# A change to a kernel

A Trainium2 kernel in raw Bass. Each change is traced through the code before it is run; then its result is given, and at the end why.

## The inputs

From the reference program:

~~~python
D_MODEL = 2048
BATCH = 1
SEQ = 256
DEPTH = 1
HEAD_DIM = 128
N_MIX_HEADS = D_MODEL // HEAD_DIM
A_HEADS = N_MIX_HEADS // 4
B_HEADS = (N_MIX_HEADS - A_HEADS) // 2
C_HEADS = N_MIX_HEADS - A_HEADS - B_HEADS
A_DK = HEAD_DIM
A_DV = HEAD_DIM
A_W = A_HEADS * A_DK
B_W = B_HEADS * HEAD_DIM
C_W = C_HEADS * HEAD_DIM
MIX_W = A_W + B_W + C_W
IN_SPLITS = [A_W, A_W, A_W, A_W, B_W, B_W, B_W, B_HEADS, C_W, C_W, C_W]
IN_COLS = sum(IN_SPLITS)
A_CHUNK = 64
B_Q_BLOCK = 128
C_BLOCK = 256
C_TOPK = 3
C_Q_BLOCK = 64
D_FF = 5632
CONV_W = 3
PLE_DIM = 256
EPS = 1e-6
TINY = 1e-30
NEG = -1e30
MIX_WIDTH = D_MODEL
ATTN_HEAD_DIM = 64
ATTN_WIDTH = MIX_WIDTH // 2
ATTN_HEADS = ATTN_WIDTH // ATTN_HEAD_DIM
DILATION_PATTERNS = ((128, 1), (512, 4), (2048, 16))
QBLK = 128
GLA_WIDTH = MIX_WIDTH - ATTN_WIDTH
GLA_HEADS = 4
GLA_KEY_WIDTH = GLA_WIDTH // 2
GLA_HEAD_DK = GLA_KEY_WIDTH // GLA_HEADS
GLA_HEAD_DV = GLA_WIDTH // GLA_HEADS
GLA_GATE_RANK = 16
GLA_GATE_TAU = 16.0
def setup_inputs(seed=0):
    out = dict(first_inputs(seed))
    for name, value in second_inputs(seed + 1).items():
        if name != "x":
            out[name + "_2"] = value
    return out
def setup_inputs(seed=0):
    import zlib
    import numpy as np
    out = dict(_drawn_inputs(seed))
    spreads = {}
    factors = {'attn_norm': 3.324,
     'fox_bf': 3.708,
     'hgrn_onorm': 7.82,
     'fox_qnorm': 8.0,
     'fox_knorm': 8.0,
     'moba_qnorm': 8.0,
     'moba_knorm': 8.0,
     'ffn_norm': 3.572,
     'conv_b': 8.0,
     'ple_norm': 200.0,
     'attn_norm_w_2': 4.369,
     'rel_bias_table_2': 13.458,
     'gla_gate_b_fwd_2': 6.519,
     'gla_gate_b_bwd_2': 6.834,
     'gla_norm_w_2': 22.958,
     'ffn_norm_w_2': 15.415,
     'final_norm_w_2': 22.344}
    for name, (base, spread) in spreads.items():
        noise = np.random.default_rng([zlib.crc32(name.encode()), seed]).standard_normal(out[name].shape)
        drawn = base * np.exp(spread * noise) if base else spread * noise
        out[name] = __import__('jax').numpy.asarray(drawn.astype(out[name].dtype))
    for name, factor in factors.items():
        out[name] = (out[name] * factor).astype(out[name].dtype)
    return out
~~~

## The kernel

This version passes the check below. Parts that the changes do not touch are left out, as marked.

~~~python
from contextlib import ExitStack
from math import log
import numpy as np
import concourse.bass as bass
from concourse import mybir
ALU = mybir.AluOpType
ACT = mybir.ActivationFunctionType
F32 = mybir.dt.float32
F32R = mybir.dt.float32r
I8 = mybir.dt.int8
AX_X = mybir.AxisListType.X
P = 128
T = 256
TB = T // P
D = 2048
KT = D // P
FF = 5632
W = 512
NG = FF // W
FT = W // P
EPS = 1e-6
NEG = -1e30
FAR = -1e34
LN_TINY = log(1e-30)
RAW = 4
SPL = 6
AHEAD = 5
HEADS_B = HEADS_C = 6
HEADS_2 = 16
LEVELS = (1, 2, 4, 8, 16, 32, 64)
GRP = 24
BUCKETS = 32
GRW = (1024 + 32) // 3
ZR = 7
ND = 2 * T - 1
# ... lines 36 to 46 left out
    masks = np.zeros((P, 15, P), np.float32)
    masks[:, 0] = i == j
    for n, size in enumerate(LEVELS):
# ... lines 50 to 64 left out
    def __init__(self, weight, col, width, kts, per=2, row0=0, source="x"):
        self.weight, self.col, self.width, self.kts, self.per = weight, col, width, kts, per
        self.row0, self.source = row0, source
        self.chunks = len(kts) // per
# ... lines 69 to 89 left out
def build(nc, g, out, const_f, const_m, hot):
# ... lines 91 to 94 left out
    def lay(panels):
        nonlocal n, q
        begin = n
        for p in panels:
            for j in range(p.chunks):
                straight[n] = (p, q, j)
                n += 1
            ends[n - 1] = q
            q += 1
        return begin, n
# ... lines 105 to 109 left out
    PLE, PLE_END = lay(ple)
    PLE_Q = straight[PLE][1]
    IN2, IN2_END = lay(second)
# ... lines 113 to 117 left out
    TOTAL = n
# ... lines 119 to 123 left out
    VEC_DMAS = 21
    bias_rows = nc.dram_tensor("bias_rows", [HEADS_2, 512], F32, kind="Internal").ap()
    with ExitStack() as ctx:
        def sb(name, shape, dt=F32, stack=ctx):
            return stack.enter_context(nc.sbuf_tensor(name, shape, dt))
        def sem(name):
            return ctx.enter_context(nc.semaphore(name))
        acc = ctx.enter_context(nc.psum_tensor("acc", [P, 4, 512], F32))
        mb = ctx.enter_context(nc.psum_tensor("mb", [P, 4, 512], F32))
# ... lines 133 to 140 left out
        masks = sb("masks", [P, 15, P], I8)
        NV = 5 * KT + 1 + 4 + 8 + 8
        vecs = sb("vecs", [P, NV])
        NORM = [vecs[:, KT * j:KT * (j + 1)] for j in range(5)]
# ... lines 145 to 192 left out
        with ExitStack() as s3:
            tail2 = sb("tail2", [P, TB, 32], F32, s3)
            reg2 = sb("reg2", [P, 12, 1024], F32, s3)
            Z = sb("Z", [P, ZR, 384], F32, s3)
# ... lines 197 to 243 left out
        ohi_ready, olo_ready = sem("ohi_ready"), sem("olo_ready")
        fin_in, fin_done, out_stored = sem("fin_in"), sem("fin_done"), sem("out_stored")
        act_link, dve_link, pool_link = sem("act_link"), sem("dve_link"), sem("pool_link")
        HG = dict(turn_q=8, turn_f=16, levels=22, forget=55, make_o=57)
        PREP1 = {4: 60, 5: 62, 7: 64, 8: 72, 10: 88, 11: 96, 13: 112, 14: 120}
        HEAD1 = [69, 72, 77, 80, 83, 86, 101, 104, 107, 125, 128, 131]
        b = IN2
        PREP2 = {7: b + 84, 8: b + 85, 10: b + 105, 11: b + 106}
        HEAD2 = [b + 87 + 2 * i for i in range(8)] + [b + 108 + 2 * i for i in range(8)]
        OSPLIT = {IN1_END - 8 + s: [s] for s in range(6)} | {OUT1 + 22: [6, 7]}
        OSPLIT |= {IN2_END - 4 + s: [4 + s] for s in range(4)} | {OUT2 + 1: [0, 1], OUT2 + 22: [2, 3]}
        OSPLIT_ORDER = [s for n in sorted(OSPLIT) for s in OSPLIT[n]]
        TAIL1, TAIL2 = FFN1 + 16 + (NG - 1) * GRP, FFN2 + 16 + (NG - 1) * GRP
        TURN = [(-2, 0, 0), (-1, 0, 1), (0, 0, 2), (2, 0, 3)]
# ... lines 258 to 260 left out
        TURN += [(OUT2 + 26, 4, 0), (OUT2 + 30, 4, 2), (FFN2, 4, 1), (FFN2 + 1, 4, 3)]
        LEVELS1 = [(0, hp, lv) for hp in range(2) for lv in range(8)]
        LEVELS2 = [(d, hp, lv) for d in range(2) for hp in range(2) for lv in range(8)]
        VEC = 11
        def level_slot(block, j):
            return HG["levels"] + 2 * j if block == 0 else IN2 + 26 + 3 * j // 2
        def split_slot(k):
            at = TURN[k][0]
            return at + (at >= 0 and at not in (0, 2, FFN1, PLE, IN2, FFN2, FFN2 + 1))
        def chunk_of(value, i):
            return value if i is None else i * GRP + value
        def grown(value, i, step):
            return value if i is None else i * step + value
        def wait_panel(eng, q):
            eng.wait_ge(panel_out[q % 2], q // 2 + 1)
        def wait_h(eng, i, d):
            if i == 0:
                eng.wait_ge(x_in[d], 16)
            elif i == 3:
                eng.wait_ge(ple_added, d + 1)
            else:
                wait_panel(eng, {1: OUT1_Q + 4, 2: FFN1_Q + 6 * NG - 4, 4: OUT2_Q + 4, 5: FFN2_Q + 6 * NG - 4}[i] + d)
        def turned_before(i, pair):
            at = [(j, d) for _, j, d in TURN].index((i, pair // 2))
            return 2 * at + pair % 2 + 1
        def norm_of(q):
            return 0 if q < OUT1_Q else 1 if q < PLE_Q else 2 if q < IN2_Q else 3 if q < OUT2_Q else 4
        def cut(buf, slot, per, width):
            return buf[:, slot, 0:per * width].rearrange("p (k n) -> p k n", k=per)
        def shape_of(n):
            if n in straight:
                return straight[n][0].per, straight[n][0].width
            return 2, W
        def panel_in(t, q):
            return acc[:, 2 * (q % 2) + t, :]
        def region(q):
            j = q if q < IN2_Q else q - IN2_Q
            if q < IN2_Q:
                r = a_reg[:, j, :] if j < 4 else bc_reg[:, j - 4, :]
            else:
                r = reg2[:, max(j - 1, 0), :]
            wide = 384 if q < IN2_Q and j >= 4 else W
            return r.rearrange("p (t n) -> p t n", t=TB), r.rearrange("p (k t) -> p k t", t=T), wide // P
        def o_turned_at(kt, block):
            if block == 0:
                if kt < 4:
                    return a_reg[:, 3, T * kt:T * kt + T]
                hh = kt - 4
                base = 3 * (1 - hh // 3) if hh < HEADS_B else 3 * (hh // 3)
                return bc_reg[:, base, T * (hh % 3):T * (hh % 3) + T]
            if kt >= 8:
                return reg2[:, 4 + (kt - 8) // 4, T * (kt % 4):T * (kt % 4) + T]
            return reg2[:, 6 + 3 * (kt // 4), T * (kt % 4):T * (kt % 4) + T]
        def head(u):
            if u < 12:
                base, s = 6 * (u // 6) + 3 * (u % 6 // 3), T * (u % 3)
                v = bc_reg[:, base + 2, :].rearrange("p (t n) -> p t n", t=TB)[:, :, P * (u % 3):P * (u % 3) + P]
                return bc_reg[:, base, s:s + T], bc_reg[:, base + 1, s:s + T], v, bc_reg[:, base, s:s + T], P
            e = u - 12
            base, s, lo = 6 + 3 * (e // 8), T * (e % 8 // 2), 64 * (e % 2)
            v = reg2[:, base + 2, :].rearrange("p (t n) -> p t n", t=TB)[:, :, 64 * (e % 8):64 * (e % 8) + 64]
            q = reg2[lo:lo + 64, base, s:s + T]
            return q, reg2[lo:lo + 64, base + 1, s:s + T], v, q, 64
        LOGITS = [((0, 128), (128, 256)), ((0, 256), (256, 256))]
        block = ctx.enter_context(nc.Block())
        @block.sync
        def _(sp):
            sp.dma_start(cf[:, :], const_f[:, 0:3 * P]).then_inc(const_in, 16)
            def load_x(d):
                sp.dma_start(h[:, :, W * d:W * d + W], x_d[:, :, W * d:W * d + W]).then_inc(x_in[d], 16)
            def load(n, base, i, src, per, width):
                if i is not None or base >= RAW:
                    sp.wait_ge(lo_ready, n - (RAW - 1))
                sp.dma_start(cut(raw, base % RAW, per, width),
                             src.rearrange("(k p) n -> p k n", p=P)).then_inc(raw_in[base % RAW], 16)
            def load_small():
                rows = []
# ... lines 338 to 345 left out
                for to, src in rows:
                    sp.dma_start(to, src.rearrange("a (k p) -> (a k) p", p=P)).then_inc(vec_in, 16)
                taps = g["conv_w"].rearrange("a c (f p) -> (a c f) p", p=P)
                sp.dma_start(stage[0:88, 1, :], taps[0:88, :]).then_inc(vec_in, 16)
                sp.dma_start(stage[0:44, 2, :], taps[88:132, :]).then_inc(vec_in, 16)
                sp.dma_start(stage[44:88, 2, :], g["conv_b"].rearrange("a (f p) -> (a f) p", p=P)).then_inc(vec_in, 16)
                sp.dma_start(fbias, g["fox_bf"].to_broadcast([P, HEADS_B])).then_inc(vec_in, 16)
                sp.dma_start(causal[:, :], const_f[:, 3 * P:3 * P + 384]).then_inc(vec_in, 16)
                sp.dma_start(alibi[:, :], const_f[:, 3 * P + 384:3 * P + 768]).then_inc(vec_in, 16)
# ... lines 355 to 358 left out
            def load_straight(a, z):
                for n in range(a, z):
                    p, _, j = straight[n]
                    rows = p.kts[j * p.per] * P
                    load(n, n, None, wd[p.weight][rows:rows + p.per * P, p.col:p.col + p.width], p.per, p.width)
# ... lines 364 to 402 left out
        def _(pool):
            links = [0]
            def link(ins):
                links[0] += 1
                ins.then_inc(pool_link, 1)
                pool.wait_ge(pool_link, links[0])
# ... lines 409 to 413 left out
            pool.memset(AT1[:, :, :, :], 0.0).then_inc(at_zero, 1)
            def inverse_root(to, sums, count, done):
                link(pool.tensor_scalar(to, sums, 1.0 / count, EPS, ALU.mult, ALU.add))
                pool.tensor_tensor(to, to, small[:, 0:1].to_broadcast([P, to.shape[1]]), ALU.pow).then_inc(done, 1)
            def norm(i):
                pool.wait_ge(squares_summed, i + 1)
                inverse_root(rstd[i], rstd[i], D, rstd_ready)
            def load_bias(e):
                pool.dma_start(Z[:, e % ZR, :], bass.AP(bias_rows.tensor, 512 * e, [[1, P], [1, 384]])).then_inc(z_in[e % ZR], 16)
# ... lines 423 to 444 left out
        def _(pe):
            def turn(out, in_):
                return pe.transpose(out, in_, ident)
            def multiply(n, base, i, per, width, kts, hi, lo, pair, first, last):
                pe.wait_ge(lo_ready, n + 1)
                wh, wl = cut(w_hi, base % SPL, per, width), cut(w_lo, base % SPL, per, width)
                for k in range(per):
                    for t in range(TB):
                        to = acc[:, 2 * pair + t, 0:width]
                        s = slice(P * t, P * t + P)
                        for m, (xx, ww) in enumerate(((hi, wh), (hi, wl), (lo, wh))):
                            mm = pe.matmul(to, xx[:, kts[k], s], ww[:, k, :], start=first and k == 0 and m == 0,
                                           stop=last and k == per - 1 and m == 2)
                mm.then_inc(mm_done, 1)
            def turn_h(k):
                _, i, d = TURN[k]
                wait_h(pe, i, d)
                if k >= 2:
                    pe.wait_ge(xlo_ready, 2 * (k - 1))
                for m in range(4):
                    for t in range(TB):
                        c = P * (4 * d + m)
                        mm = turn(mb[:, 2 * (k % 2) + m // 2, T * (m % 2) + P * t:T * (m % 2) + P * t + P],
                                  h[:, t, c:c + P])
                    if m % 2:
                        mm.then_inc(h_turned, 1)
            def turn_panel(src, banks, tiles, done):
                for k in range(tiles):
                    for t in range(TB):
                        at = T * k + P * t
                        mm = turn(mb[:, banks + at // 512, at % 512:at % 512 + P], src[:, t, P * k:P * k + P])
                mm.then_inc(done, 1)
            def pair_levels(block, j):
                steps = LEVELS1 if block == 0 else LEVELS2
                d, hp, lv = steps[j]
                k = j + (16 if block else 0)
                X = (X1 if block == 0 else X2)[:, k % 2, :].rearrange("p (h t) -> p h t", h=2)
                pe.wait_ge(x_out, k + 1)
                if j >= 2:
                    pe.wait_ge(pair_kept, (17 if block else 0) + j)
                for e in range(2):
                    if lv == 7:
                        ks, qs = (0, P) if d == 0 else (P, 0)
                        mm = pe.matmul(mb[:, k % 2, P * e:P * e + P], X[:, e, ks:ks + P], X[:, e, qs:qs + P],
                                       start=True, stop=True)
                    else:
                        for t in range(TB):
                            s = slice(P * t, P * t + P)
                            mm = pe.matmul(mb[:, k % 2, 256 * e + P * t:256 * e + P * t + P], X[:, e, s], X[:, e, s],
                                           start=True, stop=True)
                mm.then_inc(pair_made, 1)
            def diagonal(block):
                q, k = (a_reg[:, 0, :], a_reg[:, 1, :]) if block == 0 else (reg2[:, 0, :], reg2[:, 1, :])
                for e in range(4):
                    for t in range(TB):
                        s = slice(T * e + P * t, T * e + P * t + P)
                        to = mb[:, 2 + e // 2, 256 * (e % 2) + P * t:256 * (e % 2) + P * t + P]
                        for again in range(block + 1):
                            mm = pe.matmul(to, k[:, s], q[:, s], start=again == 0, stop=again == block)
                mm.then_inc(pair_made, 1)
            def make_o(block):
                AT = AT1 if block == 0 else AT2
                dv = P if block == 0 else T
                pe.wait_ge(pair_kept, 17 if block == 0 else 50)
                for t in range(TB):
                    for e in range(4):
                        to = mb[:, t, P * e:P * e + P] if block == 0 else mb[:, 2 * t + e // 2, T * (e % 2):T * (e % 2) + T]
                        srcs = [s for s in range(TB) if block == 1 or s <= t]
                        for s in srcs:
                            if block == 0:
                                v = a_reg[:, 2, :].rearrange("p (t n) -> p t n", t=TB)[:, s, P * e:P * e + P]
                            else:
                                v = reg2[:, 2 + e // 2, :].rearrange("p (t n) -> p t n", t=TB)[:, s, T * (e % 2):T * (e % 2) + T]
                            mm = pe.matmul(to, AT[:, e, s, P * t:P * t + P], v, start=s == srcs[0], stop=s == srcs[-1])
                mm.then_inc(o_made, 1)
            def scores(u):
                q, k, _, _, rows = head(u)
                to = mb[:, u % 2, :]
                if u >= 2:
                    pe.wait_ge(logits_out, u - 1)
                fox = u < HEADS_B
                fh = (u + 3) % HEADS_B
                second = u >= 12
                for t, (c, keys) in enumerate(LOGITS[second]):
                    mm = pe.matmul(to[:, c:c + keys], q[:, P * t:P * t + P], k[:, 0:keys], start=True, stop=not fox)
                    if fox:
                        for s in range(t + 1):
                            row = nlf[:, s, fh:fh + 1].to_broadcast([P, P])
                            if s < t:
                                pe.matmul(to[:, c + P:c + 2 * P], row, ones, start=False, stop=False)
                            mm = pe.matmul(to[:, c + P * s:c + P * s + P], row, upto, start=False, stop=s == t)
                return mm
            def turn_probs(u):
                second = u >= 12
                L = (L2 if second else L1)[:, u % 2, :]
                pe.wait_ge(probs_out, u + 1)
                if u >= 2:
                    pe.wait_ge(head_out, u - 1)
                to = mb[:, 2 + u % 2, :]
                if second:
                    spots = [(0, 0), (P, T), (T, P), (T + P, T + P)]
                else:
                    spots = [(0, 0), (P, P), (2 * P, T)]
                for src, dst in spots:
                    mm = turn(to[:, dst:dst + P], L[:, src:src + P])
                mm.then_inc(probs_turned, 1)
            def head_values(u):
                _, _, v, _, rows = head(u)
                second = u >= 12
                WT = (WT2 if second else WT1)[:, u % 2, :]
                lo = 64 * (u % 2) if second else 0
                to = mb[lo:lo + rows, 2 + u % 2, :]
                pe.wait_ge(probs_kept, u + 1)
                pe.matmul(to[:, 0:T], v[:, 0, :], WT[:, 0:T], start=True, stop=False)
                if second:
                    mm = pe.matmul(to[:, 0:T], v[:, 1, :], WT[:, T:2 * T], start=False, stop=True)
                else:
                    mm = pe.matmul(to[:, P:T], v[:, 1, :], WT[:, T:T + P], start=False, stop=True)
                mm.then_inc(head_made, 1)
            def head_steps(n, slots, u0):
                for i, s in enumerate(slots):
# ... lines 566 to 578 left out
                        if u == 20:
                            pe.wait_ge(prep_out, 12)
                        scores(u).then_inc(scores_made, 1)
                    if n == s + 2:
                        turn_probs(u)
                    if n == s + 3:
                        head_values(u)
            def beside(n):
                if n == VEC:
                    pe.wait_ge(vec_in, 16 * VEC_DMAS)
                    pe.wait_ge(dq_out, 1)
                    for k, (s, rows) in enumerate(((0, NV), (1, 88), (2, 88))):
                        mm = pe.transpose(mb[:, 0, P * k:P * k + rows], stage[0:rows, s, :], ident[0:rows, 0:rows])
                    mm.then_inc(vec_turned, 1)
                    pe.matmul(mb[0:HEADS_2, 1, :], table[:, :], hot_sb[:, :], start=True, stop=True).then_inc(rows_made, 1)
                if n == HG["forget"] + 3:
                    pe.wait_ge(forget_out, 1)
                    pe.matmul(mb[:, 3, 0:6], upto, lf[:, 0, :], start=True, stop=True)
                    pe.matmul(mb[:, 3, 6:12], ones, lf[:, 0, :], start=True, stop=False)
                    pe.matmul(mb[:, 3, 6:12], upto, lf[:, 1, :], start=False, stop=True).then_inc(fcum_made, 1)
                if n == HG["turn_q"]:
                    wait_panel(pe, 0)
                    turn_panel(region(0)[0], 0, 4, dq_turned)
                if n == HG["turn_f"]:
                    wait_panel(pe, 1)
                    turn_panel(region(1)[0], 2, 4, dk_turned)
                if n == HG["levels"] - 1:
                    pe.wait_ge(dk_out, 1)
                    pe.wait_ge(rows_out, 1)
                    diagonal(0)
                for j in range(len(LEVELS1)):
                    if n == level_slot(0, j) + 2:
                        pair_levels(0, j)
                if n == HG["make_o"]:
                    make_o(0)
                if n == HG["make_o"] + 4:
                    pe.wait_ge(o_scaled, 1)
                    pe.wait_ge(fcum_out, 1)
# ... lines 617 to 626 left out
                if n == IN2 + 16:
                    wait_panel(pe, IN2_Q + 1)
                    pe.wait_ge(dq_out, 2)
                    for d in range(2):
                        for t in range(TB):
                            mm = turn(mb[0:16, 0, T * d + P * t:T * d + P * t + P], tail2[:, t, 16 * d:16 * d + 16])
                    mm.then_inc(lr_turned, 1)
                if n == IN2 + 18:
                    pe.wait_ge(lr_out, 1)
                    pe.wait_ge(gate_w_in, 32)
                    for d in range(2):
                        for e in range(4):
                            mm = pe.matmul(mb[:, 2 * d + e // 2, T * (e % 2):T * (e % 2) + T],
                                           gate_w[:, d, P * e:P * e + P], lr_t[:, d, :], start=True, stop=True)
                    mm.then_inc(gates_made, 1)
                if n == IN2 + 8:
                    wait_panel(pe, IN2_Q)
                    turn_panel(region(IN2_Q)[0], 0, 4, dq_turned)
                if n == IN2 + 24:
                    wait_panel(pe, IN2_Q + 2)
                    pe.wait_ge(gates_out, 2)
                    turn_panel(region(IN2_Q + 2)[0], 2, 4, dk_turned)
                if n == IN2 + 25:
                    pe.wait_ge(dk_out, 2)
                    pe.wait_ge(dq_out, 2)
                    diagonal(1)
                for j in range(len(LEVELS2)):
                    if n == level_slot(1, j) + 2:
                        pair_levels(1, j)
                if n == IN2 + 77:
                    make_o(1)
                if n == IN2 + 82:
                    pe.wait_ge(o_scaled, 3)
                    src = reg2[:, 0:2, :].rearrange("p r n -> p (r n)").rearrange("p (t n) -> p t n", t=TB)
                    turn_panel(src, 0, 8, o_turned)
                for j, (panel, s) in enumerate(PREP2.items()):
                    if n == s:
                        pe.wait_ge(panel_out[(IN2_Q + panel) % 2], (IN2_Q + panel) // 2 + 1)
# ... lines 665 to 668 left out
                        turn_panel(region(IN2_Q + panel)[0], 2 * (j % 2), 4, prep_turned)
                head_steps(n, HEAD2, 12)
                for k, (at, _, _) in enumerate(TURN):
                    if n == at:
# ... lines 673 to 749 left out
        def _(act):
            links = [0]
            def link(ins):
                links[0] += 1
                ins.then_inc(act_link, 1)
                act.wait_ge(act_link, links[0])
            def split_hi(n, base, i, per, width):
                act.wait_ge(raw_in[base % RAW], grown(16 * (base // RAW + 1), i, 16 * GRP // RAW))
                if i is not None or base >= SPL:
                    act.wait_ge(mm_done, n - (SPL - 1))
                act.activation(cut(w_hi, base % SPL, per, width), cut(raw, base % RAW, per, width),
                               ACT.Copy).then_inc(hi_ready, 1)
            def copy_panel(q, to, func=ACT.Copy, scaled=True, rest=None):
                width = to.shape[2]
                if scaled:
                    act.wait_ge(rstd_ready, norm_of(q) + 1)
                for t in range(TB):
                    scale = rstd[norm_of(q)][:, t:t + 1] if scaled else 1.0
                    ins = act.activation(to[:, t, :], panel_in(t, q)[:, 0:width], func, scale=scale)
                    if rest is not None:
                        ins = act.activation(rest[:, t, :], panel_in(t, q)[:, width:width + rest.shape[2]], func,
                                             scale=scale)
                ins.then_inc(panel_out[q % 2], 1)
            squares = [0]
            def square(i, d):
                wait_h(act, i, d)
                for t in range(TB):
                    if squares[0]:
                        act.wait_ge(squares_out, squares[0])
                    act.activation(junk[:, :], h[:, t, W * d:W * d + W], ACT.Square,
                                   accum_out=sums[:, i % 2, t, d:d + 1]).then_inc(squares_out, 1)
                    squares[0] += 1
# ... lines 782 to 794 left out
            def square_o(block):
                act.wait_ge(pair_made, 17 if block == 0 else 50)
                dv, o_psum = (P, mb[:, 0:2, :]) if block == 0 else (T, mb[:, :, :])
                o_flat = o_psum.rearrange("p a n -> p (a n)")
                X = (X1 if block == 0 else X2)[:, :, :].rearrange("p a n -> p (a n)")
                for g8 in range(8):
                    if g8 >= 4 and dv == T:
                        act.wait_ge(osq_out, 8 + g8 - 3)
                    act.activation(X[:, dv * g8 % 1024:dv * g8 % 1024 + dv], o_flat[:, dv * g8:dv * g8 + dv], ACT.Square,
                                   accum_out=hsq[:, g8:g8 + 1]).then_inc(osq_out, 1)
            def gate_part(x, k, log):
                act.wait_ge(exp_abs if log else neg_abs, k + 1)
                if log:
                    act.activation(x, x, ACT.Ln, bias=1.0).then_inc(log1p_out, 1)
                else:
                    act.activation(x, x, ACT.Exp, scale=1.0 if k else -1.0).then_inc(exp_abs, 1)
            def level_exp(blk, j):
                k = j + 16 * blk
                X = (X1 if blk == 0 else X2)[:, k % 2, :]
                act.wait_ge(expo_out, k + 1)
                act.activation(X, X, ACT.Exp).then_inc(exp_out, 1)
            def head_steps(n, slots, u0):
                for i, s in enumerate(slots):
                    u = u0 + i
                    second = u >= 12
                    L = (L2 if second else L1)[:, u % 2, :]
                    WT = (WT2 if second else WT1)[:, u % 2, :]
# ... lines 822 to 825 left out
                            ins = act.activation(L[:, c:c + keys], L[:, c:c + keys], ACT.Exp,
                                                 bias=negmax[:, at:at + 1], accum_out=rowsum[:, at:at + 1])
                        ins.then_inc(exps_out, 1)
                    if n == s + 3:
                        act.wait_ge(probs_turned, u + 1)
                        if u >= 2:
                            act.wait_ge(head_made, u - 1)
                        width = 512 if second else 384
                        act.activation(WT[:, 0:width], mb[:, 2 + u % 2, 0:width], ACT.Copy).then_inc(probs_kept, 1)
                    if n == s + 4:
                        _, _, _, o, rows = head(u)
                        lo = 64 * (u % 2) if second else 0
                        act.wait_ge(head_made, u + 1)
                        act.activation(o, mb[lo:lo + rows, 2 + u % 2, 0:T], ACT.Copy).then_inc(head_out, 1)
            def beside(n):
# ... lines 841 to 922 left out
                if n == IN2 + 23:
                    for d in range(2):
                        gate_part(gate_abs[d], d + 1, True)
                if n == IN2 + 9:
                    act.wait_ge(dq_turned, 2)
                    act.activation(reg2[:, 0, :], mb[:, 0:2, :].rearrange("p a n -> p (a n)"), ACT.Copy,
                                   scale=float(P) ** -0.5).then_inc(dq_out, 1)
                if n == IN2 + 25:
                    act.wait_ge(dk_turned, 2)
                    act.activation(reg2[:, 1, :], mb[:, 2:4, :].rearrange("p a n -> p (a n)"), ACT.Copy).then_inc(dk_out, 1)
                for j in range(len(LEVELS2)):
# ... lines 934 to 936 left out
                    wait_panel(act, IN2_Q + 6)
                    wait_panel(act, IN2_Q + 5)
                    act.activation(gr, gr, ACT.Silu).then_inc(og_out, 1)
                if n == IN2 + 78:
                    act.wait_ge(o_made, 2)
                    act.activation(reg2[:, 0:2, :].rearrange("p a n -> p (a n)"), mb[:, :, :].rearrange("p a n -> p (a n)"),
                                   ACT.Copy).then_inc(o_out, 1)
                if n == IN2 + 79:
                    square_o(1)
                if n == IN2 + 83:
                    act.wait_ge(o_turned, 2)
                    for kt in range(8):
                        ins = act.activation(o_turned_at(8 + kt, 1), mb[:, kt // 2, T * (kt % 2):T * (kt % 2) + T], ACT.Copy,
                                             scale=gla_gain[:, kt:kt + 1])
                    ins.then_inc(o_kept, 1)
                for j, (panel, s) in enumerate(PREP2.items()):
                    if n == s + 1:
                        act.wait_ge(prep_turned, 8 + j + 1)
                        src = mb[:, 2 * (j % 2):2 * (j % 2) + 2, :].rearrange("p a n -> p (a n)")
                        act.activation(reg2[:, panel - 1, :], src, ACT.Copy,
                                       scale=64.0 ** -0.5 if j % 2 == 0 else 1.0).then_inc(prep_out, 1)
                head_steps(n, HEAD2, 12)
# ... lines 959 to 983 left out
                if n == FFN2:
                    act.dma_start(fin_g[:, :], g["final_norm_w_2"].rearrange("(a d) -> a d", a=1)
                                  .to_broadcast([P, D])).then_inc(fin_in, 16)
                if TAIL2 < n and (n - TAIL2) % 2 == 0:
                    square(5, (n - TAIL2) // 2 - 1)
# ... lines 989 to 994 left out
            def split_ahead(n):
                m = n + AHEAD
                if m < TOTAL:
                    per, width = shape_of(m)
                    split_hi(m, m, None, per, width)
            def straight_part(a, z):
                for n in range(a, z):
                    split_ahead(n)
                    beside(n)
            def ffn_part(which, base, base_q):
                groups = NG * which
                norm_no = 1 if which == 0 else 4
                def group(i, first, last):
# ... lines 1008 to 1012 left out
                    def split_hidden(n):
                        act.wait_ge(mm_done, n)
                        if which == 0:
                            act.wait_ge(prod_done, NG if last else grown(1, i, 1))
                            src = cv[:, :, :].rearrange("p a n -> p (a n)")
                        else:
                            act.wait_ge(up_turned, groups + NG if last else grown(groups + 1, i, 1))
                            src = mb[:, 0:2, :].rearrange("p a n -> p (a n)")
                        act.activation(h_hi[:, :, :].rearrange("p a n -> p (a n)"), src, ACT.Copy).then_inc(hhi_ready, 1)
                    if last:
                        split_hidden(at + 16)
# ... lines 1024 to 1087 left out
        def _(dve):
            links = [0]
            def link(ins):
                links[0] += 1
                ins.then_inc(dve_link, 1)
                dve.wait_ge(dve_link, links[0])
            def split_lo(n, base, i, per, width):
                dve.wait_ge(hi_ready, n + 1)
                dve.tensor_tensor(cut(w_lo, base % SPL, per, width), cut(raw, base % RAW, per, width),
                                  cut(w_hi, base % SPL, per, width).bitcast(F32), ALU.subtract).then_inc(lo_ready, 1)
            def add_panel(q, col):
                for t in range(TB):
                    to = h[:, t, col:col + W]
                    ins = dve.tensor_tensor(to, panel_in(t, q), to, ALU.add)
                return ins
            def sum_squares(i):
                dve.wait_ge(squares_out, 4 * TB * (i + 1))
                dve.tensor_reduce(rstd[i], sums[:, i % 2, :, :], AX_X, ALU.add).then_inc(squares_summed, 1)
            def turned_lo(k):
                _, i, d = TURN[k]
                for pair in range(2):
                    dve.wait_ge(xhi_ready, 2 * k + pair + 1)
                    for m in (2 * pair, 2 * pair + 1):
                        kt = 4 * d + m
                        ins = dve.scalar_tensor_tensor(x_lo[:, kt, :], mb[:, 2 * (k % 2) + m // 2, T * (m % 2):T * (m % 2) + T],
                                                       NORM[i][:, kt:kt + 1], x_hi[:, kt, :].bitcast(F32),
                                                       ALU.mult, ALU.subtract)
                    ins.then_inc(xlo_ready, 1)
                if i and k % 4 == 3:
                    sum_squares(i)
            def level_parts(blk, j):
                d, hp, lv = (LEVELS1 if blk == 0 else LEVELS2)[j]
                k = j + 16 * blk
                B = (B1 if blk == 0 else (BF2, BB2)[d])[:, 512 * hp:512 * hp + 512]
                X = (X1 if blk == 0 else X2)[:, k % 2, :]
                return d, hp, lv, k, B, X
# ... lines 1124 to 1146 left out
                def whole(c):
                    return r[:, :, c, e0:e0 + 1].to_broadcast([P, 2, 64])
# ... lines 1149 to 1153 left out
            def level_mult(blk, j):
                d, hp, lv, k, B, X = level_parts(blk, j)
                size = LEVELS[lv] if lv < 7 else P
                q, kk = (a_reg[:, 0, :], a_reg[:, 1, :]) if blk == 0 else (reg2[:, 0, :], reg2[:, 1, :])
                x = X.rearrange("p (b s l) -> p b s l", s=2, l=size)
                dve.wait_ge(exp_out, k + 1)
                for half, src in ((d, kk), (1 - d, q)):
                    s = src[:, 512 * hp:512 * hp + 512].rearrange("p (b s l) -> p b s l", s=2, l=size)
                    ins = dve.tensor_tensor(x[:, :, half, :], x[:, :, half, :], s[:, :, half, :], ALU.mult)
                ins.then_inc(x_out, 1)
            def level_keep(blk, j):
                d, hp, lv, k, _, _ = level_parts(blk, j)
                A = (AT1 if blk == 0 else AT2)[:, :, :, :].rearrange("p h s (a l) -> p h (s a) l", l=P)
                dve.wait_ge(pair_made, (17 if blk else 0) + 1 + j + 1)
                dve.wait_ge(pair_kept, (17 if blk else 0) + 1 + j)
                if lv == 7:
                    dve.tensor_copy(A[:, 2 * hp:2 * hp + 2, 1 + d, :], mb[:, k % 2, 0:256].rearrange("p (h l) -> p h l", h=2))\
                        .then_inc(pair_kept, 1)
                    return
                for e in range(2):
                    ins = dve.copy_predicated(A[:, 2 * hp + e, 0:4:3, :],
                                              masks[:, 1 + 7 * d + lv:2 + 7 * d + lv, :].to_broadcast([P, 2, P]),
                                              mb[:, k % 2, 256 * e:256 * e + 256].rearrange("p (b l) -> p b l", b=2))
                ins.then_inc(pair_kept, 1)
            def diagonal_keep(blk):
                A = (AT1 if blk == 0 else AT2)[:, :, :, :].rearrange("p h s (a l) -> p h (s a) l", l=P)
                dve.wait_ge(pair_made, (17 if blk else 0) + 1)
                dve.wait_ge(at_zero, blk + 1)
                for e in range(4):
                    ins = dve.copy_predicated(A[:, e, 0:4:3, :], masks[:, 0:1, :].to_broadcast([P, 2, P]),
                                              mb[:, 2 + e // 2, 256 * (e % 2):256 * (e % 2) + 256].rearrange("p (b l) -> p b l", b=2))
                ins.then_inc(pair_kept, 1)
            def scan(B, src, back):
                for e in range(4):
                    a, z = B[:, T * e:T * e + T], src[:, T * e:T * e + T]
                    if back:
                        a, z = a[:, ::-1], z[:, ::-1]
                    ins = dve.tensor_tensor_scan(a, scanm[:, :], z, 0.0, ALU.mult, ALU.add)
                ins.then_inc(decay_out, 1)
            def head_steps(n, slots, u0):
                for i, s in enumerate(slots):
                    u = u0 + i
                    second = u >= 12
                    L = (L2 if second else L1)[:, u % 2, :]
                    if n == s + 1:
                        S = mb[:, u % 2, :]
# ... lines 1200 to 1216 left out
                        for t, (c, keys) in enumerate(LOGITS[second]):
                            at = 2 * (u % 2) + t
                            ins = dve.tensor_reduce(negmax[:, at:at + 1], L[:, c:c + keys], AX_X, ALU.max, negate=True)
                        ins.then_inc(logits_out, 1)
                    if n == s + 2:
                        dve.wait_ge(exps_out, u + 1)
                        at = 2 * (u % 2)
                        link(dve.reciprocal(rowinv[:, at:at + 2], rowsum[:, at:at + 2]))
# ... lines 1225 to 1228 left out
            def beside(n):
# ... lines 1230 to 1245 left out
                if n == HG["turn_f"] + 4:
# ... lines 1247 to 1254 left out
                    scan(B1, LG1, False)
                if n == HG["levels"]:
                    dve.wait_ge(decay_out, 1)
                if n == HG["levels"]:
                    diagonal_keep(0)
                for j in range(len(LEVELS1)):
                    if n == level_slot(0, j):
# ... lines 1262 to 1264 left out
                    if n == level_slot(0, j) + 3:
                        level_keep(0, j)
                if n == HG["make_o"] + 3:
                    dve.wait_ge(orstd, 1)
                    dve.wait_ge(o_out, 1)
# ... lines 1270 to 1287 left out
                if n in (IN2 + 20, IN2 + 21):
                    d = n - IN2 - 20
                    B = (BF2, BB2)[d][:, :]
                    dve.wait_ge(gates_out, d + 1)
                    dve.scalar_tensor_tensor(gate_abs[d], B, -1.0, B, ALU.mult, ALU.min).then_inc(neg_abs, 1)
                if n in (IN2 + 24, IN2 + 25):
                    d = n - IN2 - 24
                    B, X = (BF2, BB2)[d][:, :], gate_abs[d]
# ... lines 1296 to 1298 left out
                    scan((BF2, BB2)[d], X, d == 1)
                if n == IN2 + 26:
                    dve.wait_ge(decay_out, 3)
                    diagonal_keep(1)
                for j in range(len(LEVELS2)):
                    if n == level_slot(1, j):
                        level_expo(1, j)
                    if n == level_slot(1, j) + 1:
                        level_mult(1, j)
                    if n == level_slot(1, j) + 3:
                        level_keep(1, j)
                if n in (IN2 + 80, IN2 + 81):
                    dve.wait_ge(orstd, 2)
                    dve.wait_ge(o_out, 2)
                    dve.wait_ge(og_out, 2)
                    t = n - IN2 - 80
                    for e in range(4):
                        o = reg2[:, t, T * e:T * e + T]
                        ins = dve.scalar_tensor_tensor(o, o, hrs[:, 4 * t + e:4 * t + e + 1], gr[:, t, T * e:T * e + T],
                                                       ALU.mult, ALU.mult)
                    ins.then_inc(o_scaled, 1)
                head_steps(n, HEAD2, 12)
                if n in OSPLIT:
                    blk = n >= IN2
# ... lines 1323 to 1350 left out
            def split_ahead(n):
                m = n + AHEAD
                if m < TOTAL:
                    per, width = shape_of(m)
                    split_lo(m, m, None, per, width)
            def straight_part(a, z):
                for n in range(a, z):
                    split_ahead(n)
                    beside(n)
# ... lines 1360 to 1368 left out
                    def split_hidden():
                        dve.wait_ge(hhi_ready, groups + NG if last else grown(groups + 1, i, 1))
                        src = (cv[:, :, :] if which == 0 else mb[:, 0:2, :]).rearrange("p a n -> p (a n)")
                        dve.tensor_tensor(h_lo[:, :, :].rearrange("p a n -> p (a n)"), src,
                                          h_hi[:, :, :].rearrange("p a n -> p (a n)").bitcast(F32), ALU.subtract)\
                            .then_inc(hlo_ready, 1)
# ... lines 1375 to 1437 left out
NAMES = ["x", "p", "attn_norm", "w_in", "fox_bf", "lb_logits", "hgrn_onorm", "fox_qnorm", "fox_knorm",
# ... lines 1439 to 1442 left out
def kernel(**inputs):
# ... lines 1444 to 1447 left out
    def give(name, a):
        arrays[name] = a
        return nc.dram_tensor(name, a.shape, mybir.dt.from_np(a.dtype), kind="ExternalInput").ap()
    for name in NAMES:
        aps[name] = give(f"in_{name}", np.ascontiguousarray(inputs[name]))
    cf, masks, hot = shape_constants()
    consts = [give("const_f", cf), give("const_m", masks), give("const_hot", hot)]
    out = nc.dram_tensor("out", (1, T, D), F32, kind="ExternalOutput").ap()
# ... lines 1456 to 1459 left out
~~~

## The check

Each version is built for the chip and then run in the instruction-level simulator with its race detector on. The run must end, and the outputs must be finite and agree with the reference within bounds. A version can fail by a data race, a semaphore race, a deadlock, NaN or inf, wrong values, a read of memory that it has not written, or a refusal by the build. The simulator fills memory that was never written with NaN and refuses most reads of bytes that still belong to an earlier tile. The race detector takes semaphore waits and drains, with what follows from them, as order. Queue order serves between TensorE's matmuls and transposes, except in the row-tile case below; on another engine it does not order a compute instruction's write after an earlier compute instruction's read, whatever the distance. It also counts as data races, when nothing orders them, two engines on one PSUM bank and 32-partition quadrant, reads included; two matmuls from different row tiles of one tiling mode into one bank and quadrant; and two Pool instructions in which different Q7 cores both read or both write the same 16 partitions, the cores being counted from each operand's start partition. A wait on an engine's compute instruction covers its earlier compute instructions. Most reads of SBUF or PSUM bytes last written under another tensor's name are refused, padding included.

## Change 1, to the kernel above

~~~diff
--- before.py
+++ after.py
@@ -244,12 +244,12 @@
         ohi_ready, olo_ready = sem("ohi_ready"), sem("olo_ready")
         fin_in, fin_done, out_stored = sem("fin_in"), sem("fin_done"), sem("out_stored")
         act_link, dve_link, pool_link = sem("act_link"), sem("dve_link"), sem("pool_link")
-        HG = dict(turn_q=8, turn_f=16, levels=22, forget=55, make_o=57)
+        HG = dict(turn_q=9, turn_f=17, levels=23, forget=55, make_o=57)
         PREP1 = {4: 60, 5: 62, 7: 64, 8: 72, 10: 88, 11: 96, 13: 112, 14: 120}
         HEAD1 = [69, 72, 77, 80, 83, 86, 101, 104, 107, 125, 128, 131]
         b = IN2
-        PREP2 = {7: b + 84, 8: b + 85, 10: b + 105, 11: b + 106}
-        HEAD2 = [b + 87 + 2 * i for i in range(8)] + [b + 108 + 2 * i for i in range(8)]
+        PREP2 = {7: b + 80, 8: b + 81, 10: b + 103, 11: b + 104}
+        HEAD2 = [b + 83 + 2 * i for i in range(8)] + [b + 106 + 2 * i for i in range(8)]
         OSPLIT = {IN1_END - 8 + s: [s] for s in range(6)} | {OUT1 + 22: [6, 7]}
         OSPLIT |= {IN2_END - 4 + s: [4 + s] for s in range(4)} | {OUT2 + 1: [0, 1], OUT2 + 22: [2, 3]}
         OSPLIT_ORDER = [s for n in sorted(OSPLIT) for s in OSPLIT[n]]
@@ -263,7 +263,7 @@
         LEVELS2 = [(d, hp, lv) for d in range(2) for hp in range(2) for lv in range(8)]
         VEC = 11
         def level_slot(block, j):
-            return HG["levels"] + 2 * j if block == 0 else IN2 + 26 + 3 * j // 2
+            return HG["levels"] + 2 * j if block == 0 else IN2 + 26 + 11 * j // 8
         def split_slot(k):
             at = TURN[k][0]
             return at + (at >= 0 and at not in (0, 2, FFN1, PLE, IN2, FFN2, FFN2 + 1))
@@ -488,10 +488,12 @@
                         mm = pe.matmul(mb[:, k % 2, P * e:P * e + P], X[:, e, ks:ks + P], X[:, e, qs:qs + P],
                                        start=True, stop=True)
                     else:
+                        size = LEVELS[lv]
+                        xq = X[:, e, :].rearrange("p (t b s l) -> p t b s l", t=TB, s=2, l=size)
                         for t in range(TB):
-                            s = slice(P * t, P * t + P)
-                            mm = pe.matmul(mb[:, k % 2, 256 * e + P * t:256 * e + P * t + P], X[:, e, s], X[:, e, s],
-                                           start=True, stop=True)
+                            c = P * e + 64 * t
+                            to = mb[:, k % 2, c:c + 64].rearrange("p (b l) -> p b l", l=size)
+                            mm = pe.matmul(to, X[:, e, P * t:P * t + P], xq[:, t, :, 1 - d, :], start=True, stop=True)
                 mm.then_inc(pair_made, 1)
             def diagonal(block):
                 q, k = (a_reg[:, 0, :], a_reg[:, 1, :]) if block == 0 else (reg2[:, 0, :], reg2[:, 1, :])
@@ -579,9 +581,9 @@
                         if u == 20:
                             pe.wait_ge(prep_out, 12)
                         scores(u).then_inc(scores_made, 1)
-                    if n == s + 2:
+                    if n == s + 3:
                         turn_probs(u)
-                    if n == s + 3:
+                    if n == s + 4:
                         head_values(u)
             def beside(n):
                 if n == VEC:
@@ -602,7 +604,7 @@
                 if n == HG["turn_f"]:
                     wait_panel(pe, 1)
                     turn_panel(region(1)[0], 2, 4, dk_turned)
-                if n == HG["levels"] - 1:
+                if n == HG["levels"]:
                     pe.wait_ge(dk_out, 1)
                     pe.wait_ge(rows_out, 1)
                     diagonal(0)
@@ -639,23 +641,23 @@
                             mm = pe.matmul(mb[:, 2 * d + e // 2, T * (e % 2):T * (e % 2) + T],
                                            gate_w[:, d, P * e:P * e + P], lr_t[:, d, :], start=True, stop=True)
                     mm.then_inc(gates_made, 1)
-                if n == IN2 + 8:
+                if n == IN2 + 9:
                     wait_panel(pe, IN2_Q)
                     turn_panel(region(IN2_Q)[0], 0, 4, dq_turned)
-                if n == IN2 + 24:
+                if n == IN2 + 25:
                     wait_panel(pe, IN2_Q + 2)
                     pe.wait_ge(gates_out, 2)
                     turn_panel(region(IN2_Q + 2)[0], 2, 4, dk_turned)
-                if n == IN2 + 25:
+                if n == IN2 + 26:
                     pe.wait_ge(dk_out, 2)
                     pe.wait_ge(dq_out, 2)
                     diagonal(1)
                 for j in range(len(LEVELS2)):
                     if n == level_slot(1, j) + 2:
                         pair_levels(1, j)
-                if n == IN2 + 77:
+                if n == IN2 + 73:
                     make_o(1)
-                if n == IN2 + 82:
+                if n == IN2 + 78:
                     pe.wait_ge(o_scaled, 3)
                     src = reg2[:, 0:2, :].rearrange("p r n -> p (r n)").rearrange("p (t n) -> p t n", t=TB)
                     turn_panel(src, 0, 8, o_turned)
@@ -826,13 +828,13 @@
                             ins = act.activation(L[:, c:c + keys], L[:, c:c + keys], ACT.Exp,
                                                  bias=negmax[:, at:at + 1], accum_out=rowsum[:, at:at + 1])
                         ins.then_inc(exps_out, 1)
-                    if n == s + 3:
+                    if n == s + 4:
                         act.wait_ge(probs_turned, u + 1)
                         if u >= 2:
                             act.wait_ge(head_made, u - 1)
                         width = 512 if second else 384
                         act.activation(WT[:, 0:width], mb[:, 2 + u % 2, 0:width], ACT.Copy).then_inc(probs_kept, 1)
-                    if n == s + 4:
+                    if n == s + 5:
                         _, _, _, o, rows = head(u)
                         lo = 64 * (u % 2) if second else 0
                         act.wait_ge(head_made, u + 1)
@@ -923,11 +925,11 @@
                 if n == IN2 + 23:
                     for d in range(2):
                         gate_part(gate_abs[d], d + 1, True)
-                if n == IN2 + 9:
+                if n == IN2 + 10:
                     act.wait_ge(dq_turned, 2)
                     act.activation(reg2[:, 0, :], mb[:, 0:2, :].rearrange("p a n -> p (a n)"), ACT.Copy,
                                    scale=float(P) ** -0.5).then_inc(dq_out, 1)
-                if n == IN2 + 25:
+                if n == IN2 + 26:
                     act.wait_ge(dk_turned, 2)
                     act.activation(reg2[:, 1, :], mb[:, 2:4, :].rearrange("p a n -> p (a n)"), ACT.Copy).then_inc(dk_out, 1)
                 for j in range(len(LEVELS2)):
@@ -937,13 +939,13 @@
                     wait_panel(act, IN2_Q + 6)
                     wait_panel(act, IN2_Q + 5)
                     act.activation(gr, gr, ACT.Silu).then_inc(og_out, 1)
-                if n == IN2 + 78:
+                if n == IN2 + 74:
                     act.wait_ge(o_made, 2)
                     act.activation(reg2[:, 0:2, :].rearrange("p a n -> p (a n)"), mb[:, :, :].rearrange("p a n -> p (a n)"),
                                    ACT.Copy).then_inc(o_out, 1)
+                if n == IN2 + 75:
+                    square_o(1)
                 if n == IN2 + 79:
-                    square_o(1)
-                if n == IN2 + 83:
                     act.wait_ge(o_turned, 2)
                     for kt in range(8):
                         ins = act.activation(o_turned_at(8 + kt, 1), mb[:, kt // 2, T * (kt % 2):T * (kt % 2) + T], ACT.Copy,
@@ -1170,10 +1172,12 @@
                     dve.tensor_copy(A[:, 2 * hp:2 * hp + 2, 1 + d, :], mb[:, k % 2, 0:256].rearrange("p (h l) -> p h l", h=2))\
                         .then_inc(pair_kept, 1)
                     return
+                size = LEVELS[lv]
+                mask = masks[:, 1 + 7 * d + lv, :].rearrange("p (b s l) -> p b s l", s=2, l=size)[:, :, 1 - d, :]
                 for e in range(2):
-                    ins = dve.copy_predicated(A[:, 2 * hp + e, 0:4:3, :],
-                                              masks[:, 1 + 7 * d + lv:2 + 7 * d + lv, :].to_broadcast([P, 2, P]),
-                                              mb[:, k % 2, 256 * e:256 * e + 256].rearrange("p (b l) -> p b l", b=2))
+                    to = A[:, 2 * hp + e, 0:4:3, :].rearrange("p t (b s l) -> p t b s l", s=2, l=size)[:, :, :, 1 - d, :]
+                    src = mb[:, k % 2, P * e:P * e + P].rearrange("p (t b l) -> p t b l", t=TB, l=size)
+                    ins = dve.copy_predicated(to, mask.unsqueeze(1).to_broadcast([P, TB, 64 // size, size]), src)
                 ins.then_inc(pair_kept, 1)
             def diagonal_keep(blk):
                 A = (AT1 if blk == 0 else AT2)[:, :, :, :].rearrange("p h s (a l) -> p h (s a) l", l=P)
@@ -1218,7 +1222,7 @@
                             at = 2 * (u % 2) + t
                             ins = dve.tensor_reduce(negmax[:, at:at + 1], L[:, c:c + keys], AX_X, ALU.max, negate=True)
                         ins.then_inc(logits_out, 1)
-                    if n == s + 2:
+                    if n == s + 3:
                         dve.wait_ge(exps_out, u + 1)
                         at = 2 * (u % 2)
                         link(dve.reciprocal(rowinv[:, at:at + 2], rowsum[:, at:at + 2]))
@@ -1255,7 +1259,7 @@
                     scan(B1, LG1, False)
                 if n == HG["levels"]:
                     dve.wait_ge(decay_out, 1)
-                if n == HG["levels"]:
+                if n == HG["levels"] + 1:
                     diagonal_keep(0)
                 for j in range(len(LEVELS1)):
                     if n == level_slot(0, j):
@@ -1299,6 +1303,7 @@
                     scan((BF2, BB2)[d], X, d == 1)
                 if n == IN2 + 26:
                     dve.wait_ge(decay_out, 3)
+                if n == IN2 + 27:
                     diagonal_keep(1)
                 for j in range(len(LEVELS2)):
                     if n == level_slot(1, j):
@@ -1307,11 +1312,11 @@
                         level_mult(1, j)
                     if n == level_slot(1, j) + 3:
                         level_keep(1, j)
-                if n in (IN2 + 80, IN2 + 81):
+                if n in (IN2 + 76, IN2 + 77):
                     dve.wait_ge(orstd, 2)
                     dve.wait_ge(o_out, 2)
                     dve.wait_ge(og_out, 2)
-                    t = n - IN2 - 80
+                    t = n - IN2 - 76
                     for e in range(4):
                         o = reg2[:, t, T * e:T * e + T]
                         ins = dve.scalar_tensor_tensor(o, o, hrs[:, 4 * t + e:4 * t + e + 1], gr[:, t, T * e:T * e + T],
~~~

### Trace

1. The hunks in order.
 - HG: `turn_q` 8→9, `turn_f` 16→17, `levels` 22→23. PREP2 becomes b+80, 81, 103, 104. HEAD2 becomes b+83.. and b+106.., step 2.
 - `level_slot` block 1: `3*j//2` becomes `11*j//8`.
 - `pair_levels`: the moving operand is only one half of each pair of blocks. Output is 64 columns at `P*e+64*t` in bank `mb[k%2]`.
 - PE `head_steps`: turn at s+3, values at s+4. ACT: WT copy at s+4, output copy at s+5. DVE: reciprocal at s+3.
 - PE `diagonal(0)` at `levels`; block 1's q turn at IN2+9, k turn +25, diagonal +26, `make_o(1)` +73, o turn +78.
 - ACT: q copy +10, k copy +26, o copy +74, `square_o` +75, turned o +79.
 - DVE: `level_keep` with strided destination and mask; `diagonal_keep` at levels+1 and IN2+27; o scaling at +76 and +77.

2. Do the compact products hold the right columns? `level_mult` writes keys into half `d` and queries into half `1 - d`. The stationary operand is all 128 columns of X for one t. The moving operand `xq[:, t, :, 1 - d, :]` holds the queries. With size 1, `(t b s l)` is 2·64·2·1 = 256 and the rhs is 64×1. With size 8 it is 2·8·2·8 and the rhs is 8×8. With size 64 it is 2·1·2·64 and the rhs is 1×64. The output view `(b l)` has 64/size by size, the same shape. Keys stay on output partitions, as before.

3. Does the keep read exactly those columns? Source columns for e=1 are 128..255, split t·b·l with 64 per t, which matches `c = P*e + 64*t`. The destination is `[P,2,64/size,size]` in half `1-d`. The mask has the same shape, with step 0 on t. No unwritten PSUM column is read: four matmuls fill 0..255. Level 7 keeps its own form in 0..255. The output stays inside one 2 KiB bank.

4. Is a required mask column dropped? A cross-half pair for direction d has its query in half `1-d`, and that half is copied. The mask contents are in `shape_constants`, left out. Copied products are only those of key half and query half if the mask says so, and the operand halves in `level_mult` imply this meaning.

5. Are the operands legal? DVE reads one PSUM tensor and SBUF for the mask. Each operand has three free dims, and partitions come from dim 0 alone. In the matmul the rhs steps 2·size along the free dimension. The Trainium skill warns that non-contiguous PSUM access slows matmuls; the output here is dense. X's dtype declaration is left out, so a rule of one dtype on short runs cannot be tested.

6. PSUM reuse in the levels. `pair_levels(0, j)` waits `pair_kept >= j`, which covers the diagonal and levels 0..j-2; the bank last held level j-2. For block 1 it waits 17+j, which is the same. j=2 waits 19 = 17 + diagonal + level 0. `diagonal(1)` waits `dk_out` 2, so ACT has finished reading banks 2 and 3. These close.

7. Block 0 slots: j=15 gives 53, product at 55, keep at 56, and `make_o` at 57 waits `pair_kept` 17 = 1+16. `diagonal(0)` on PE is at 23 and `diagonal_keep(0)` on DVE at 24, ahead of `level_mult(0,0)` at 24. `VEC` 11 waits `dq_out` 1; ACT's copy in block 0 is left out.

8. Block 1 slots from IN2: j = 0,1,2,3,4 give 26, 27, 28, 30, 31; j=16 gives 48; j=31 gives 68, keep 71. `make_o(1)` at 73 waits 50 = 17+1+32. ACT's k copy at +26 waits for PE's turn at +25. PE's diagonal at +26 waits for that copy. ACT entering +26 needs `mm_done` IN2+26, the product of slot +25, so no cycle arises.

9. X2 reuse: does `level_expo(1,2)` at +28 overwrite X2[0] while PE reads it for level 0 at +28? Under the old spacing the distance from j to j+2 was always 3, and `level_keep(j)`, earlier in the same loop, waits for `pair_made` of j. Now the distance is sometimes 2 (26→28), so that keep at +29 comes later. Only a wait inside `level_expo` orders this pair, and that body is left out. If it waits for `pair_made` of j-2, PE supplies it in slot +28 from `x_out` made at +27, with no cycle. This stays open and no fault can be claimed.

10. DVE at +27: `diagonal_keep(1)` waits `pair_made` 18 from PE +26, then `level_mult(1,0)`; `level_keep(1,0)` at +29 waits 19 and `pair_kept` 18. Increments of `pair_kept` stay in order.

11. Head pipeline, u at s=83: scores 83, logits 84, reciprocal and turn 86, WT copy and values 87, output 88. u+2 has s=87: scores wait `logits_out` from 84+. Its turn at 90 waits `head_out >= u+1`, given at 88. DVE at 86 handles u's reciprocal before logits of later heads in the ascending loop. `rowsum` uses two alternating pairs of columns. PE's values wait on ACT in the same slot, and ACT needs only the earlier product. This closes.

12. Consumers of the heads. First half: s=97, output at 102. Second half: s=120, output at 125, against 126 before. Neither is later than before, so the splits at `OUT2 + 1` and `OUT2 + 22` are not crowded. In block 1 the output at 131+5 = 136 belongs to HEAD1, and its split at `OUT1 + 22` is later.

13. PREP2 against banks: the o turn at +78 fills banks 0..3, ACT empties them at +79, PREP panel 7 is at +80. Head 19's output at 102 precedes 103 and 104. `scores(20)` at +106 waits `prep_out` 12; ACT gives it at +105. The waits in front of these prep turns are left out.

14. PREP1 against HEAD1, unchanged numbers: a panel has s=72, while head 0 (s=69) now turns at 72 and ends at 74, against 71 and 73 before. If its turn came at 72, used bank 2 and waited for `head_out` 1, PE would block before `head_values(0)`. Its banks, waits and place relative to `head_steps` are left out. The printed `head_values` has no wait for `prep_out`, so with block 1's prep-first order bank 2 would already have clashed before the change. That suggests other banks, though it proves nothing. Open.

15. o path: `make_o` 73, copy 74, squares 75, scaling 76/77 waiting `orstd`, `o_out`, `og_out`, turn 78 waiting `o_scaled` 3, copy 79. The chain keeps its relative distances. The slot of the `Silu` is left out.

16. No printed line yields a fault. The compact product and its keep agree in every dimension. The riskiest access is the earlier rewrite of X2 in step 9, whose ordering line is in the unseen `level_expo`, followed by the prep turn of step 14. The riskiest printed new access is the compact PSUM read, closed by `dve.wait_ge(pair_made, (17 if blk else 0) + 1 + j + 1)`. The forecast is a pass, with a data race or a deadlock as the lesser possibilities.

Verdict before the run: it passes the check (chance of passing: 66 in 100).

### Result

The version passed the check.

## Why change 1 passed

A near version deadlocked:

~~~text
DeadlockException: Deadlock detected!
simulate(): machine quiescent with 49 timeline(s) still parked — deadlock:
  core 0 I-10127: parked on SemWait { wait: SyncWait { sync_type: semaphore, id: 171, ant_name: Some("o_turned"), wait_mode: sem_ge_imm, wait_value: Some(2), wait_reg: None }, receive_overhead_ns: 8 }
  core 0 I-12518: parked on SemWait { wait: SyncWait { sync_type: semaphore, id: 104, ant_name: Some("hi_ready"), wait_mode: sem_ge_imm, wait_value: Some(542), wait_reg: None }, receive_overhead_ns: 7 }
[cut]
~~~

From that version to this one:

~~~diff
--- before.py
+++ after.py
@@ -658,5 +658,5 @@
                 if n == IN2 + 73:
                     make_o(1)
-                if n == IN2 + 74:
+                if n == IN2 + 78:
                     pe.wait_ge(o_scaled, 3)
                     src = reg2[:, 0:2, :].rearrange("p r n -> p (r n)").rearrange("p (t n) -> p t n", t=TB)
@@ -946,5 +946,5 @@
                 if n == IN2 + 75:
                     square_o(1)
-                if n == IN2 + 75:
+                if n == IN2 + 79:
                     act.wait_ge(o_turned, 2)
                     for kt in range(8):
~~~

The tight place is the output chain of block 1, where three engines meet. PE's turn runs `pe.wait_ge(o_scaled, 3)`. Block 0 gives 1, and DVE gives 2 and 3 in slots `n in (IN2 + 76, IN2 + 77)`. DVE opens each slot with `split_ahead`, so slot +76 first waits `hi_ready` for chunk +81. ACT gives that in its own slot +76.

The near version had the PE turn at +74 and ACT's `act.wait_ge(o_turned, 2)` at +75. ACT stops at +75, so DVE gets no `hi_ready` for slot +76, never scales, and PE never turns. The message shows two sides of this: parks on `o_turned` 2 and on `hi_ready` 542. PE's park on `o_scaled` is likely, in the part cut.

Here the lines are `if n == IN2 + 78:` on PE and `if n == IN2 + 79:` on ACT. DVE's slot +77 needs ACT's split of +82, which needs `mm_done` at IN2+77, meaning products up to +76. PE has issued these before it stops at +78. Moving only the ACT line would not be enough: ACT's slot +76 needs `mm_done` at IN2+76, which includes product +75, behind a PE stopped at +74 (not run). The rule comes from the code: a wait in slot n may need another engine's work only from slots that engine can reach without it.

On a chip. No chip run of this version is shown, and a pass in the simulator leaves that open.

The trace in hindsight. The forecast was right. Step 15 decided this place, and its claim that the chain "keeps its relative distances" is true: every slot moves down by 4. It did not count the chain against `split_ahead`, so the cycle that the near version met was never tested.

Step 12 says "In block 1 the output at 131+5 = 136 belongs to HEAD1". HEAD1 belongs to block 0, and the sum 136 is right.

Steps 4, 9, 13, 14 and part of 15 rest on left-out lines; the bank argument of step 14 is a guess. The pass settles, for the checker, the X2 rewrite at distance 2, the prep turns beside the heads, and the mask contents. The slot counts in steps 6 to 8, 10 and 11 recount correctly.

To carry over. When slots of a chain across engines are moved in a slot-driven kernel, count for each wait which slot its producer must reach, and check that the per-slot `split_ahead` and product waits let it get there while the waiter stands still.
